# A change to a kernel

A Trainium2 kernel in Tile for eight cores. Each change is traced through the code before it is run; then its result is given, and at the end why.

## The inputs

From the reference program:

~~~python
D_MODEL = 1024
BATCH = 1
SEQ = 128
DEPTH = 1
DEC_BATCH = 1
DEC_SEQ = 256
PAST_LEN = 128
GRID_W = 64
NA_HEADS = 8
NA_HEAD_DIM = 64
NA_WIDTH = NA_HEADS * NA_HEAD_DIM
WIN_H_MAX = 8
WIN_W = 16
COL_BLOCK = 16
COL_SPAN = COL_BLOCK + WIN_W
CTX_Q_BLOCK = 128
FNET_GROUPS = 4
FNET_GROUP_DIM = 64
FNET_WIDTH = FNET_GROUPS * FNET_GROUP_DIM
CONV_WIDTH = 256
CONV_KERNEL = 31
N_BRANCH = 3
IN_COLS = 3 * NA_WIDTH + FNET_WIDTH + 2 * CONV_WIDTH + N_BRANCH * D_MODEL
N_MOD = 6
MOE_GROUPS = 4
EXPERTS_PER_GROUP = 8
N_EXPERTS = MOE_GROUPS * EXPERTS_PER_GROUP
EXPERT_TOPK = 2
EXPERT_HIDDEN = 256
EPS = 1e-6
NEG_INF = -1e30
kernel_name = 'hybrid_na_fnet_conv_hmoe_diffusion_step'
_drawn_inputs = setup_float32
def setup_float32(seed: int = 0) -> dict:
    key = jax.random.key(0)
    ks = iter(jax.random.split(key, 40))
    def nrm(shape, scale):
        return jax.random.normal(next(ks), shape, jnp.float32) * scale
    d = D_MODEL
    return {
        'x_prompt': nrm((BATCH, SEQ, d), 1.0),
        'x_sample': nrm((DEC_BATCH, DEC_SEQ, d), 1.0),
        'cache_k': nrm((DEC_BATCH, DEPTH, NA_HEADS, PAST_LEN, NA_HEAD_DIM), 1.0),
        'cache_v': nrm((DEC_BATCH, DEPTH, NA_HEADS, PAST_LEN, NA_HEAD_DIM), 1.0),
        'c': nrm((DEC_BATCH, d), 1.0),
        'c_ctx': nrm((d,), 1.0),
        'w_mod': nrm((DEPTH, d, N_MOD * d), 0.5 * d ** -0.5),
        'b_mod': nrm((DEPTH, N_MOD * d), 0.02),
        'norm1_g': 1.0 + nrm((DEPTH, d), 0.05),
        'w_in': nrm((DEPTH, d, IN_COLS), d ** -0.5),
        'rpb': nrm((DEPTH, NA_HEADS, 2 * WIN_H_MAX - 1, 2 * WIN_W - 1), 0.1),
        'w_attn_o': nrm((DEPTH, NA_WIDTH, d), NA_WIDTH ** -0.5),
        'w_fnet': nrm((DEPTH, FNET_WIDTH, d), FNET_WIDTH ** -0.5),
        'conv_dw': nrm((DEPTH, CONV_KERNEL, CONV_WIDTH), CONV_KERNEL ** -0.5),
        'conv_b': nrm((DEPTH, CONV_WIDTH), 0.02),
        'conv_ln_g': 1.0 + nrm((DEPTH, CONV_WIDTH), 0.05),
        'conv_ln_b': nrm((DEPTH, CONV_WIDTH), 0.02),
        'w_conv_o': nrm((DEPTH, CONV_WIDTH, d), CONV_WIDTH ** -0.5),
        'w_out': nrm((DEPTH, d, d), d ** -0.5),
        'norm2_g': 1.0 + nrm((DEPTH, d), 0.05),
        'w_group': nrm((DEPTH, d, MOE_GROUPS), d ** -0.5),
        'b_group': nrm((DEPTH, MOE_GROUPS), 0.01),
        'w_router': nrm((DEPTH, d, N_EXPERTS), d ** -0.5),
        'b_router': nrm((DEPTH, N_EXPERTS), 0.01),
        'w1': nrm((DEPTH, N_EXPERTS, d, EXPERT_HIDDEN), d ** -0.5),
        'w3': nrm((DEPTH, N_EXPERTS, d, EXPERT_HIDDEN), d ** -0.5),
        'w2': nrm((DEPTH, N_EXPERTS, EXPERT_HIDDEN, d), EXPERT_HIDDEN ** -0.5),
        'final_g': 1.0 + nrm((d,), 0.05),
    }
def setup_float32(seed=0):
    import zlib
    import numpy as np
    out = dict(_drawn_inputs(seed))
    spreads = {}
    factors = {'cache_k': 3.934,
     'cache_v': 3.151,
     'rpb': 64.0,
     'conv_b': 8.0,
     'conv_ln_g': 6.199,
     'conv_ln_b': 8.0,
     'norm2_g': 2.68,
     'b_group': 8.0,
     'b_router': 8.0}
    for name, (base, spread) in spreads.items():
        noise = np.random.default_rng([zlib.crc32(name.encode()), seed]).standard_normal(out[name].shape)
        drawn = base * np.exp(spread * noise) if base else spread * noise
        out[name] = __import__('jax').numpy.asarray(drawn.astype(out[name].dtype))
    for name, factor in factors.items():
        out[name] = (out[name] * factor).astype(out[name].dtype)
    return out
def setup_inputs():
    return {k: jnp.asarray(v).astype(jnp.bfloat16) for k, v in setup_float32(0).items()}
~~~

## The kernel

This version passes the check below. Parts that the changes do not touch are left out, as marked.

~~~python
import numpy as np
import ml_dtypes
from concourse import mybir
import concourse.bass as bass
BF = mybir.dt.bfloat16
F32 = mybir.dt.float32
HF = mybir.dt.float16
ALU = mybir.AluOpType
ACTF = mybir.ActivationFunctionType
AX = mybir.AxisListType
G8 = [list(range(8))]
ALL = ("core_a", "core_b", "hbm")
EPS = 1e-6
C = 64
def input_shard_spec():
    return {
        "cache_k": (None, None, ALL, None, None),
        "cache_v": (None, None, ALL, None, None),
        "c": (None, ALL),
        "c_ctx": (ALL,),
        "w_mod": (None, ALL, None),
        "rpb": (None, ALL, None, None),
# ... lines 23 to 28 left out
def _constants():
    p = np.arange(128)
    ident = np.eye(128)
# ... lines 32 to 35 left out
    small = np.concatenate([ident, upper, upper + ident, stack, iota1, flip], axis=1)
# ... lines 37 to 52 left out
    return f(small), h(dft), h(d64), f(neg)
def bc(ap, n):
    return bass.AP(ap.tensor, ap.offset, [*[list(d) for d in ap.ap], [0, n]])
def kernel(tc, ins, outs):
    nc = tc.nc
    V, S, P, T, SP = nc.vector, nc.scalar, nc.gpsimd, nc.tensor, nc.sync
# ... lines 59 to 63 left out
    pid = nc.partition_id()
    with tc.tile_pool(name="sb", bufs=1) as sb, tc.tile_pool(name="ps", bufs=8, space=bass.MemoryType.PSUM) as psp:
        share = {
            "hall": "xt", "ry0": "hT", "ht": "junk", "yt0": "junk2", "w2_3": "wmod", "w2_2": "win",
        }
        def st(name, shape, dt=BF):
            return sb.tile(shape, dt, name=name, tag=share.get(name, name))
        def ps():
            return psp.tile([128, 512], F32, name="bank", tag="bank")
        def psh():
            return psp.tile([128, 1024], HF, name="bank", tag="bank")
        def psb():
            return psp.tile([128, 1024], BF, name="bank", tag="bank")
        queue = []
        hold = []
        AFTER = mybir.DependencyInfo(mybir.DependencyClass.Sync, mybir.DependencyReason.DATA)
        def ld(out, in_, depth=4, small=False):
            i = SP.dma_start(out=out, in_=in_)
            if small:
                return
            if hold:
                tc.add_manual_dep(i.ins, hold.pop().ins.name, AFTER)
            if len(queue) >= depth:
                tc.add_manual_dep(i.ins, queue[-depth].ins.name, AFTER)
            queue.append(i)
# ... lines 89 to 91 left out
        S.dma_start(out=cc_raw[:, 0:1], in_=ins["c_ctx"][:].rearrange("(p o) -> p o", o=1))
        S.dma_start(out=cc_raw[:, 1:2], in_=ins["c"][0].rearrange("(p o) -> p o", o=1))
# ... lines 94 to 97 left out
        ones1k = st("ones1k", [128, 1])
# ... lines 99 to 101 left out
        wmod = st("wmod", [128, 6144])
        for h in range(2):
            SP.dma_start(out=wmod[:, 1024 * h:1024 * h + 1024], in_=ins["w_mod"][0][:, 1024 * h:1024 * h + 1024])
        xt = st("xt", [128, 3, 1024])
        xs_v = ins["x_sample"][0].rearrange("(j p) d -> j p d", p=128)
        SP.dma_start(out=xt[:, 0, :], in_=ins["x_prompt"][0])
        SP.dma_start(out=xt[:, 1, :], in_=xs_v[0])
        SP.dma_start(out=xt[:, 2, :], in_=xs_v[1])
        small = st("small", [128, 608])
        S.dma_start(out=small[:], in_=small_d[:, :])
        ident, upper, upperi, stack, iota1, flip = (small[:, 0:128], small[:, 128:256], small[:, 256:384], small[:, 384:416], small[:, 416:480], small[:, 480:608])
        vecs = st("vecs", [56, 128])
        S.dma_start(out=vecs[0:48, :], in_=ins["b_mod"][0].rearrange("(b p) -> b p", p=128))
        S.dma_start(out=vecs[48:56, :], in_=ins["norm1_g"][0].rearrange("(b p) -> b p", p=128))
        win = st("win", [128, 8, 256])
        w_in = ins["w_in"][0]
        def load_win(lo, n, off):
            SP.dma_start(out=win[:, :, lo:lo + n], in_=w_in[:, bass.ds(off, n)].rearrange("(k p) n -> p k n", p=128))
        wac = st("wac", [128, 8, 64])
        SP.dma_start(out=wac[:, :, 0:32], in_=w_in[:, bass.ds(pid * 32 + 1792, 32)].rearrange("(k p) n -> p k n", p=128))
        SP.dma_start(out=wac[:, :, 32:64], in_=w_in[:, bass.ds(pid * 32 + 2048, 32)].rearrange("(k p) n -> p k n", p=128))
# ... lines 123 to 126 left out
        SP.dma_start(out=cdw[0:31, :], in_=ins["conv_dw"][0])
        ck = st("ck", [128, 64])
        SP.dma_start(out=ck[:], in_=ins["cache_k"][0, 0, 0])
        braw = st("braw", [64, 7, 64])
        rp = ins["rpb"][:, :, :, :]
        SP.dma_start(out=braw[:], in_=bass.AP(rp.tensor, rp.offset + 4 * 31 - 48, [[1, 64], [31, 7], [1, 64]]))
        neg = st("neg", [64, 64])
        SP.dma_start(out=neg[:], in_=neg_d[:, :])
# ... lines 135 to 137 left out
        SP.dma_start(out=vctx[:], in_=ins["cache_v"][0, 0, 0])
# ... lines 139 to 143 left out
        d64 = st("d64", [64, 64], HF)
        ld(d64[:], d64_d[bass.ds(pid % 2, 1), :, :].rearrange("o a b -> (o a) b"), small=True)
        lnv = st("lnv", [20, 128])
        lnl = ((0, 8, ins["norm2_g"][0]), (8, 16, ins["final_g"][:]), (16, 18, ins["conv_ln_g"][0]), (18, 20, ins["conv_ln_b"][0]))
        for h in range(2, 6):
            lo, hi, v = lnl[h - 2]
            ld(lnv[lo:hi, :], v.rearrange("(b p) -> b p", p=128), small=True)
            ld(wmod[:, 1024 * h:1024 * h + 1024], ins["w_mod"][0][:, 1024 * h:1024 * h + 1024])
        wgt = st("wgt", [128, 8, 384])
        for m in range(3):
            for h in range(2):
                ld(wgt[:, 4 * h:4 * h + 4, 128 * m:128 * m + 128], w_in[512 * h:512 * h + 512, bass.ds(pid * 128 + 2304 + 1024 * m, 128)].rearrange("(k p) n -> p k n", p=128))
        xo = st("xo", [48, 1024])
        wfc = st("wfc", [128, 4, 128])
        wo = st("wo", [128, 4, 128])
        wout = st("wout", [128, 1024])
        wr = st("wr", [128, 8, 36])
        rb = st("rb", [48, 36])
        cols = bass.ds(pid * 128, 128)
        for k in range(2):
            ld(wfc[:, k, :], ins["w_fnet"][0][:, cols].rearrange("(r k i) d -> k r i d", r=8, k=2)[k], small=True)
        w13 = [st(f"w13_{e}", [128, 8, 512]) for e in range(4)]
        quarters = []
        for e in range(4):
            for h in range(2):
                for lo, w in ((0, "w1"), (256, "w3")):
                    quarters.append((w13[e][:, 4 * h:4 * h + 4, lo:lo + 256], ins[w][0, e][512 * h:512 * h + 512].rearrange("(k p) f -> p k f", p=128)))
        def load_w13(n):
            for _ in range(n):
                ld(*quarters.pop(0))
        for k in range(4):
            ld(wo[:, k, :], ins["w_attn_o"][0][:, cols].rearrange("(r k i) d -> k r i d", r=8, k=4)[k], small=True)
        ld(wfc[:, 2:4, :], ins["w_conv_o"][0][:, cols].rearrange("(k p) d -> p k d", p=128), small=True)
        ld(wout[:], ins["w_out"][0][cols, :])
        load_w13(2)
        ld(xo[0:16, :], ins["x_prompt"][0][bass.ds(pid * 16, 16), :], small=True)
        ld(xo[16:48, :], ins["x_sample"][0].rearrange("(j p) d -> j p d", p=128)[:, bass.ds(pid * 16, 16), :], small=True)
        ld(wr[:, :, 0:4], ins["w_group"][0].rearrange("(k p) n -> p k n", p=128), small=True)
        ld(wr[:, :, 4:36], ins["w_router"][0].rearrange("(k p) n -> p k n", p=128), small=True)
        load_w13(1)
        ld(rb[:, 0:4], bass.AP(ins["b_group"][0].tensor, 0, [[0, 48], [1, 4]]), small=True)
        ld(rb[:, 4:36], bass.AP(ins["b_router"][0].tensor, 0, [[0, 48], [1, 32]]), small=True)
        load_w13(2)
        blk = {}
        def open_block(dsts):
            blk["ctx"] = tc.collective(replica_groups=G8, shared_outs=dsts, sems=len(dsts))
            blk["cc"] = blk["ctx"].__enter__()
            blk["sems"] = list(blk["cc"].sems)
        def close_block():
            blk["ctx"].__exit__(None, None, None)
        def send(dst, src, sizes, **kw):
            r = blk["sems"].pop(0)
            inc = blk["cc"].remote_dma_broadcast_einops(dst, src, remote_sem=r, sizes=sizes or None, **kw)
            blk["cc"].wait_inc(r, inc, acquire=[dst])
        def gather(dst, src, pat, **sizes):
            send(dst, src, sizes, repeat=pat)
        def a2a(dst, src, pat, **sizes):
            send(dst, src, sizes, rearrange=pat)
        jsi = lambda ap: ap.rearrange("p (j s i) -> p j s i", j=3, s=8)
        own = lambda ap: ap.rearrange("p s (j i) -> p j s i", j=3)
        r8 = lambda t: t[:, 0:384].rearrange("p (k t) -> p k t", k=8)
        r4 = lambda t: t[:, 0:192].rearrange("p (k t) -> p k t", k=4)
        rm1 = st("rm1", [128, 8, 32], F32)
        rf = st("rf", [128, 2, 384], HF)
        rz = st("rz", [128, 3, 256], HF)
        ro = st("ro", [128, 4, 384], HF)
        rm2 = st("rm2", [128, 8, 64], F32)
        rkv = st("rkv", [128, 8, 128])
        rws = [st(f"rw{h}", [128, 8, 192], HF) for h in range(2)]
        open_block([rm1[:], rz[:], rf[:], ro[:], rm2[:], rws[0][:], rws[1][:]])
# ... lines 214 to 216 left out
        P.memset(zs[:], 0.0)
        def warm(n, dep=None, w=256):
            d = wz[:] if dep is None else dep
            t = ps()
            for _ in range(n):
                T.matmul(t[0:1, 0:w], lhsT=d[:, 0:1], rhs=wz[0:d.shape[0], 0:w], start=True, stop=True)
# ... lines 223 to 225 left out
        sc = st("sc", [128, 2], HF)
# ... lines 227 to 237 left out
        junk = st("junk", [128, 1024])
        junk2 = st("junk2", [128, 1024])
        rstd = st("rstd", [128, 3], F32)
        identh = st("identh", [128, 128], HF)
        xh = st("xh", [128, 3, 1024], HF)
        def rstd_x(j):
            c1 = slice(j, j + 1)
            V.tensor_scalar(out=rstd[:, c1], in0=ss[:, c1], scalar1=1.0 / 1024, scalar2=EPS, op0=ALU.mult, op1=ALU.add)
            P.tensor_tensor(out=rstd[:, c1], in0=rstd[:, c1], in1=mhalf[:, c1], op=ALU.pow)
        def scale_x(j):
            V.tensor_scalar(out=xh[:, j, :], in0=xt[:, j, :], scalar1=rstd[:, j:j + 1], scalar2=None, op0=ALU.mult)
        V.scalar_tensor_tensor(out=junk2[:], in0=xt[:, 0, :], scalar=1.0, in1=xt[:, 0, :], op0=ALU.mult, op1=ALU.mult, accum_out=ss[:, 0:1])
# ... lines 250 to 252 left out
        V.scalar_tensor_tensor(out=junk2[:, 0:512], in0=xt[:, 2, 512:1024], scalar=1.0, in1=xt[:, 2, 512:1024], op0=ALU.mult, op1=ALU.mult, accum_out=ss[:, 2:3])
# ... lines 254 to 256 left out
        V.tensor_tensor(out=ss[:, 2:3], in0=ss[:, 2:3], in1=ss2[:], op=ALU.add)
# ... lines 258 to 262 left out
        bmod, g1 = vc[:, 0:48], vc[:, 48:56]
        md = st("md", [128, 32], F32)
        V.tensor_reduce(out=md[:], in_=rm1[:].rearrange("p r f -> p f r"), axis=AX.X, op=ALU.add)
        scale_x(1)
        mdb = st("mdb", [128, 16, 2], F32)
        V.tensor_tensor(out=mdb[:], in0=md[:].rearrange("p (b c) -> p b c", c=2), in1=bc(bmod[:, 0:16], 2), op=ALU.add)
        scale_x(2)
        A1 = st("A1", [128, 8, 2], F32)
        V.scalar_tensor_tensor(out=A1[:], in0=mdb[:, 8:16, :], scalar=1.0, in1=bc(g1, 2), op0=ALU.add, op1=ALU.mult)
        hT = st("hT", [128, 8, 384], HF)
# ... lines 273 to 275 left out
        for kt in range(8):
# ... lines 277 to 280 left out
        def hmod(kt, c, sl, x):
            if kt >= 5:
                S.activation(hT[:, kt, sl], x, ACTF.Identity, bias=mdb[:, kt, c:c + 1], scale=A1[:, kt, c:c + 1])
            else:
                V.tensor_scalar(out=hT[:, kt, sl], in0=x, scalar1=A1[:, kt, c:c + 1], scalar2=mdb[:, kt, c:c + 1], op0=ALU.mult, op1=ALU.add)
        for kt in korder:
# ... lines 287 to 292 left out
        for kt in korder:
# ... lines 294 to 300 left out
        for n, kt in enumerate(korder):
# ... lines 302 to 306 left out
        for n, kt in enumerate(korder):
# ... lines 308 to 325 left out
        V.scalar_tensor_tensor(out=zall[:], in0=tg[:], scalar=1.0, in1=pa[0:32, 0:384], op0=ALU.add, op1=ALU.mult)
# ... lines 327 to 332 left out
        def vu(j):
            lo = 64 if j == 0 else 128
            t = ps()
            for kt in range(8):
                T.matmul(t[:, 0:256 - lo], lhsT=hT[:, kt, 128 * j:128 * j + 128], rhs=win[:, kt, lo:256], start=kt == 0, stop=kt == 7)
            pvu.append(t)
# ... lines 339 to 348 left out
        rs = st("rs", [128, 3], F32)
# ... lines 350 to 366 left out
        szt = st("szt", [128, 96], HF)
        V.tensor_copy(szt[:], pzt[:, 0:96])
        gather(rz[:], szt[:], "R p (j c) -> S p j (R c)", j=3)
        vu(1)
        vu(2)
        kv0 = st("kv0", [128, 128])
        v0 = st("v0", [128, 64], HF)
        vtok = st("vtok", [128, 2, 64], HF)
        uf = st("uf", [128, 3, 64], HF)
        V.tensor_copy(uf[:, 0, :], pvu[0][:, 128:192])
        S.copy(v0[:], pvu[0][:, 64:128])
        def norm(j):
            n = 128 if j == 0 else 384
            V.reciprocal(rs[:, j:j + 1], sm[:, j:j + 1])
            V.tensor_scalar(out=pn[:, j, 0:n], in0=pe[:, j, 0:n], scalar1=rs[:, j:j + 1], scalar2=None, op0=ALU.mult)
# ... lines 382 to 400 left out
        tf = st("tf", [64, 2, 384], HF)
        V.tensor_scalar(out=tf[:, :, 128:384], in0=pf2[0:64, 0:512].rearrange("p (a b) -> p a b", a=2), scalar1=1.0 / 128, scalar2=None, op0=ALU.mult)
        S.activation(tf[:, :, 0:128], pf[0:64, 0:256].rearrange("p (a b) -> p a b", a=2), ACTF.Copy, scale=1.0 / np.sqrt(128 * 64))
        sg = st("sg", [128, 3, 384], HF)
        def gate(m):
            pgt = ps()
            for kt in range(8):
                T.matmul(pgt[:, 0:384], lhsT=wgt[:, kt, 128 * m:128 * m + 128], rhs=hT[:, kt, :], start=kt == 0, stop=kt == 7)
            S.activation(sg[:, m, :], pgt[:, 0:384], ACTF.Tanh, scale=0.5)
        pln = psb()
        T.transpose(pln[:, 0:20], lnv[:], ident[0:20, 0:20])
        lnh = st("lnh", [128, 4], F32)
# ... lines 413 to 415 left out
        g2, gf = vc2[:, 0:8], vc2[:, 8:16]
# ... lines 417 to 422 left out
            V.bn_aggr(out=zmv[:, j, :], in_=zst[:, j, :])
        V.tensor_scalar(out=zr[:], in0=zmv[:, :, 1], scalar1=EPS, scalar2=None, op0=ALU.add)
        P.tensor_tensor(out=zr[:], in0=zr[:], in1=mhalf[:], op=ALU.pow)
        po = ps()
        vk = [vtok[:, 0, :], vtok[:, 1, :], vctx[:]]
        for j in (1, 2):
            for k in range(3):
                T.matmul(po[0:64, 128 * j:128 * j + 128], lhsT=vk[k], rhs=pTs[:, pslots[(j, k)], :], start=k == 0, stop=k == 2)
        T.matmul(po[0:64, 0:128], lhsT=v0[:], rhs=pTs[:, pslots[(0, 0)], :], start=True, stop=True)
        so = st("so", [64, 384], HF)
        S.copy(so[:], po[0:64, 0:384])
        gather(ro[:], so[:], "R (k i) t -> S (R i) k t", i=16)
        pz = ps()
        T.matmul(pz[0:32, 0:384], lhsT=d64[:, 0:32], rhs=tf[:, 0, :], start=True, stop=False)
        T.matmul(pz[0:32, 0:384], lhsT=d64[:, 32:64], rhs=tf[:, 1, :], start=False, stop=True)
        sf = st("sf", [32, 384], HF)
        S.copy(sf[:], pz[0:32, 0:384])
        gather(rf[:], sf[:], "R (k i) t -> S (R i) k t", i=16)
        gate(0)
        gate(1)
        def proj(w, k0, nk, rhs):
            t = ps()
            for k in range(nk):
                T.matmul(t[:, 0:384], lhsT=w[:, k0 + k, :], rhs=rhs[:, k, :], start=k == 0, stop=k == nk - 1)
            return t
        def gated(m, pr):
            t = st(f"mg{m}", [128, 384], HF)
            V.scalar_tensor_tensor(out=t[:], in0=sg[:, m, :], scalar=1.0, in1=pr[:, 0:384], op0=ALU.add, op1=ALU.mult)
            return t
# ... lines 452 to 455 left out
        for k in range(2):
            for j in range(3):
                T.transpose(pzb[k][:, 128 * j:128 * j + 128], zc[:, j, 128 * k:128 * k + 128], identh[:])
        pof = proj(wfc, 0, 2, rf)
        zh = st("zh", [128, 2, 384], HF)
        zt = st("zt", [128, 2, 384], HF)
        zn = st("zn", [128, 2, 384], HF)
        def zlin(k):
            V.tensor_scalar(out=zh[:, k, :], in0=pzb[k][:, 0:384], scalar1=lnh[:, k:k + 1], scalar2=lnh[:, 2 + k:3 + k], op0=ALU.mult, op1=ALU.add)
        def ztanh(k):
            S.activation(zt[:, k, :], pzb[k][:, 0:384], ACTF.Tanh, bias=lnh[:, 2 + k:3 + k], scale=lnh[:, k:k + 1])
        ztanh(0)
        zlin(1)
        ztanh(1)
        zlin(0)
        mg1 = gated(1, pof)
        gate(2)
        for k in (0, 1):
            V.scalar_tensor_tensor(out=zn[:, k, :], in0=zt[:, k, :], scalar=1.0, in1=zh[:, k, :], op0=ALU.add, op1=ALU.mult)
        poa = proj(wo, 0, 4, ro)
        poc = proj(wfc, 2, 2, zn)
        mg0 = gated(0, poa)
        V.tensor_tensor(out=mg0[:], in0=mg0[:], in1=mg1[:], op=ALU.add)
        pm2 = ps()
        for b in range(16, 48):
            T.matmul(pm2[:, 2 * (b - 16):2 * (b - 16) + 2], lhsT=wmod[:, 128 * b:128 * b + 128], rhs=sc[:], start=True, stop=True)
        m2 = st("m2", [128, 64], F32)
        S.activation(m2[:], pm2[:, 0:64], ACTF.Copy, scale=0.5)
        gather(rm2[:], m2[:], "R p f -> S p R f")
        mg2 = gated(2, poc)
        mg = st("mg", [128, 384], HF)
        V.tensor_tensor(out=mg[:], in0=mg2[:], in1=mg0[:], op=ALU.add)
# ... lines 488 to 494 left out
                if d1 == 0:
                    evict = evict_
            a2a(rws[h][:], sw[:].rearrange("p s d t -> p s (d t)"), "R p S f -> S p R f")
        md2 = st("md2", [128, 64], F32)
        V.tensor_reduce(out=md2[:], in_=rm2[:].rearrange("p r f -> p f r"), axis=AX.X, op=ALU.add)
        mdb2 = st("mdb2", [128, 32, 2], F32)
        V.tensor_tensor(out=mdb2[:], in0=md2[:].rearrange("p (b c) -> p b c", c=2), in1=bc(bmod[:, 16:48], 2), op=ALU.add)
        A2 = st("A2", [128, 8, 2], F32)
        V.scalar_tensor_tensor(out=A2[:], in0=mdb2[:, 16:24, :], scalar=1.0, in1=bc(g2, 2), op0=ALU.add, op1=ALU.mult)
        S.copy(kv0[:], pvu[0][:, 0:128])
        close_block()
        iotah = st("iotah", [128, C], HF)
        V.tensor_copy(iotah[:], iota1)
        hold.append(evict)
        warm(12, mg[:])
        load_w13(9)
        pxo = psb()
        for kt in range(8):
            T.transpose(pxo[:, 48 * kt:48 * kt + 48], xo[:, 128 * kt:128 * kt + 128], ident[0:48, 0:48])
        def expand(name, src, dt=F32, f=1.0):
            t = st(name, [128, 8, 48], dt)
            S.activation(t[:, :, 0:16], bc(src[:, :, 0], 16), ACTF.Copy, scale=f)
            S.activation(t[:, :, 16:48], bc(src[:, :, 1], 32), ACTF.Copy, scale=f)
            return t
        B2x = expand("B2x", mdb2[:, 8:16, :], HF)
        xoT = st("xoT", [128, 8, 48])
        S.copy(xoT[:], pxo[:, 0:384].rearrange("p (k t) -> p k t", k=8))
        M2x = expand("M2x", mdb2[:, 0:8, :], f=0.5)
        A2x = expand("A2x", A2[:])
        pB = psh()
        for kt in range(8):
            T.transpose(pB[0:48, 128 * kt:128 * kt + 128], B2x[:, kt, :], identh[:])
        prb = ps()
        for kt in range(8):
# ... lines 529 to 532 left out
        V.tensor_tensor(out=rbt[:], in0=prb[0:48, 0:36], in1=rb[:], op=ALU.add)
        x2 = st("x2", [128, 8, 48], F32)
        xa = st("xa", [128, 8, 48], HF)
        sq2 = st("sq2", [128, 8, 48])
# ... lines 537 to 539 left out
        pys = []
        for h in range(2):
            py = ps()
            pys.append(py)
            for r in range(8):
                T.matmul(py[:, 0:192], lhsT=identh[:], rhs=rws[h][:, r, :], start=r == 0, stop=r == 7)
        for h in range(2):
            sl = slice(4 * h, 4 * h + 4)
            V.tensor_tensor(out=x2[:, sl], in0=r4(pys[h]), in1=M2x[:, sl], op=ALU.mult)
            V.tensor_tensor(out=x2[:, sl], in0=x2[:, sl], in1=xoT[:, sl], op=ALU.add)
            S.activation(sq2[:, sl], x2[:, sl], ACTF.Square)
            V.tensor_tensor(out=xa[:, sl], in0=x2[:, sl], in1=A2x[:, sl], op=ALU.mult)
            for kt in range(4 * h, 4 * h + 4):
                T.matmul(pss2[0:48, 0:1], lhsT=sq2[:, kt, :], rhs=ones1k[:], start=kt == 0, stop=kt == 7)
            for kt in range(4 * h, 4 * h + 4):
                T.matmul(plg[0:48, 0:36], lhsT=xa[:, kt, :], rhs=wr[:, kt, :], start=kt == 0, stop=kt == 7)
            for kt in range(4 * h, 4 * h + 4):
                T.transpose(pht[0:48, 128 * kt:128 * kt + 128], xa[:, kt, :], identh[:])
        def rstd_from(name, t, n=48):
            r = st(name, [n, 1], F32)
            V.tensor_scalar(out=r[:], in0=t[0:n, 0:1], scalar1=EPS, scalar2=None, op0=ALU.add)
            P.tensor_tensor(out=r[:], in0=r[:], in1=mhalf[0:n, 0:1], op=ALU.pow)
            return r
        r2 = rstd_from("r2", pss2)
        call = st("call", [128, 3, 4], F32)
        mem = st("mem", [128, 3, 4], HF)
        hall = st("hall", [128, 2, 3, 512], HF)
        rys = [st("ry0", [128, 8, 256]), st("ry1", [128, 8, 128])]
        yalls = [st("yall0", [128, 2, 1024]), st("yall1", [128, 1, 1024])]
        open_block([mem[:], hall[:, 0], call[:], hall[:, 1], rys[0][:], rys[1][:], yalls[0][:], yalls[1][:], rkv[:]])
        warm(22, xa[:, 7, :])
        lg = st("lg", [48, 36], F32)
        V.scalar_tensor_tensor(out=lg[:], in0=plg[0:48, 0:36], scalar=r2[:], in1=rbt[:], op0=ALU.mult, op1=ALU.add)
        ht = st("ht", [48, 1024], HF)
# ... lines 574 to 576 left out
        V.tensor_reduce(out=gm[:, 0:1], in_=lg[:, 0:4], axis=AX.X, op=ALU.max)
        oh = st("oh", [48, 4], F32)
        V.tensor_scalar(out=oh[:], in0=lg[:, 0:4], scalar1=gm[:, 0:1], scalar2=-1e30, op0=ALU.is_lt, op1=ALU.mult)
        elm = st("elm", [48, 32], F32)
        V.tensor_tensor(out=elm[:].rearrange("p (a b) -> p a b", a=4), in0=lg[:, 4:36].rearrange("p (a b) -> p a b", a=4), in1=bc(oh[:], 8), op=ALU.add)
        mx = st("mx", [48, 8], F32)
        V.max(out=mx[:], in_=elm[:])
        msk = st("msk", [48, 32], HF)
        V.tensor_scalar(out=msk[:], in0=elm[:], scalar1=mx[:, 1:2], scalar2=None, op0=ALU.is_ge)
        a2a(mem[:], msk[:].rearrange("p (s f) -> p s f", s=8), "R (j i) S f -> S (R i) j f", i=16)
        V.tensor_tensor(out=ht[:, 0:512], in0=ht[:, 0:512], in1=B2t[:, 0:512], op=ALU.add)
# ... lines 588 to 591 left out
        V.tensor_scalar(out=nm1[:], in0=mx[:, 0:1], scalar1=-1.0, scalar2=None, op0=ALU.mult)
        V.tensor_scalar(out=gm[:, 1:2], in0=gm[:, 0:1], scalar1=-1.0, scalar2=None, op0=ALU.mult)
# ... lines 594 to 600 left out
        V.scalar_tensor_tensor(out=cbm[:], in0=msk[:], scalar=1.0, in1=ex[:], op0=ALU.mult, op1=ALU.mult, accum_out=s2[:])
        V.tensor_tensor(out=s2[:], in0=s2[:], in1=sgm[:], op=ALU.mult)
# ... lines 603 to 617 left out
        V.scalar_tensor_tensor(out=pos[:], in0=ppos[:, 0:12], scalar=1.0, in1=mem[:].rearrange("p a b -> p (a b)"), op0=ALU.add, op1=ALU.mult)
# ... lines 619 to 622 left out
        def pairview(t, pr):
            a = t if isinstance(t, bass.AP) else t[:]
            return bass.AP(a.tensor, a.offset + 2 * pr, [list(a.ap[0]), [4, 3], [1, 2], [0, C]])
# ... lines 626 to 629 left out
        V.tensor_scalar(out=comb[:], in0=cbm[:], scalar1=s2[:], scalar2=None, op0=ALU.mult)
# ... lines 631 to 643 left out
        def up(pr, ph, dts):
            for dt in dts:
                for eo in range(2):
                    T.matmul(ph[64 * eo:64 * eo + 64, :], lhsT=xg[:, pr, dt, 64 * eo:64 * eo + 64], rhs=w13[2 * pr + eo][:, dt, :], start=dt == 0, stop=dt == 7)
        def silu(pr, ph):
            tt = st(f"tt{pr}", [128, 256], F32)
            hg = st(f"hg{pr}", [128, 256], F32)
            hid = st(f"hid{pr}", [128, 256])
            S.activation(tt[:], ph[:, 0:256], ACTF.Tanh, scale=0.5)
            V.scalar_tensor_tensor(out=hg[:], in0=tt[:], scalar=1.0, in1=ph[:, 0:256], op0=ALU.add, op1=ALU.mult)
            V.scalar_tensor_tensor(out=hid[:], in0=hg[:], scalar=0.5, in1=ph[:, 256:512], op0=ALU.mult, op1=ALU.mult)
            return hid
        def hid_t(pr, hid):
            hdT = st(f"hdT{pr}", [128, 2, 128])
            pt = psb()
            for k in range(2):
                T.transpose(pt[:, 128 * k:128 * k + 128], hid[:, 128 * k:128 * k + 128], ident)
            S.copy(hdT[:], pt[:, 0:256].rearrange("p (a b) -> p a b", a=2))
            return hdT
        ysb = st("ysb", [128, 2, 1024])
        def down(pr, hdT):
            for hf in range(2):
                t = ps()
                for k in range(2):
                    for eo in range(2):
                        T.matmul(t[64 * eo:64 * eo + 64, :], lhsT=hdT[:, k, 64 * eo:64 * eo + 64], rhs=w2[2 * pr + eo][:, k, 512 * hf:512 * hf + 512], start=k == 0, stop=k == 1)
                (S.copy if hf or pr == 0 else V.tensor_copy)(ysb[:, pr, 512 * hf:512 * hf + 512], t[:])
        PIECES = ((0, 2), (2, 3))
        sys = [st(f"sy{q}", [128, 8, 8, 16 * (hi - lo)]) for q, (lo, hi) in enumerate(PIECES)]
        accs = {}
        def scatter(q, pr, dts=range(8)):
            lo, hi = PIECES[q]
            n = 128 * (hi - lo)
            per = 512 // n
            if q not in accs:
                accs[q] = [ps() for _ in range(8 // per)]
            for dt in dts:
                c = n * (dt % per)
                T.matmul(accs[q][dt // per][:, c:c + n], lhsT=ysb[:, pr, 128 * dt:128 * dt + 128], rhs=swT[:, pr, :, lo:hi, :].rearrange("p r j i -> p r (j i)"), start=pr == 0 and dt % per == 0, stop=pr == 1, skip_group_check=True)
            if pr == 1 and dts[-1] == 7:
                for b, t in enumerate(accs[q]):
                    o = sys[q][:, :, per * b:per * b + per, :].rearrange("p s d t -> p d s t")
                    (S.copy if b % 2 else V.tensor_copy)(o, t[:].rearrange("p (d s t) -> p d s t", d=per, s=8))
                a2a(rys[q][:], sys[q][:].rearrange("p s d t -> p s (d t)"), "R p S f -> S p R f")
        M5x = expand("M5x", mdb2[:, 24:32, :])
# ... lines 689 to 700 left out
        SP.dma_start(out=outs[2][0, 0].rearrange("h (a b) d -> (h a) b d", a=16), in_=rkv[:, :, 0:64])
        SP.dma_start(out=outs[3][0, 0].rearrange("h (a b) d -> (h a) b d", a=16), in_=rkv[:, :, 64:128])
        up(1, ph1, range(6, 8))
        hid1 = silu(1, ph1)
        down(0, hd0)
        hd1 = hid_t(1, hid1)
        scatter(0, 0, range(4))
        down(1, hd1)
        scatter(0, 0, range(4, 8))
        scatter(0, 1)
        scatter(1, 0)
        scatter(1, 1)
        x3 = st("x3", [128, 8, 48], F32)
        yg = st("yg", [128, 8, 48], HF)
        sq3 = st("sq3", [128, 8, 48])
        ytok = outs[1][0].rearrange("(j p) d -> j p d", p=128)
        paccs = []
        for q, (lo, hi) in enumerate(PIECES):
            n = 16 * (hi - lo)
            pacc = ps()
            paccs.append(pacc)
            for r in range(8):
                T.matmul(pacc[:, 0:8 * n], lhsT=ident, rhs=rys[q][:, r, :], start=r == 0, stop=r == 7)
        for q, (lo, hi) in enumerate(PIECES):
            sl = slice(16 * lo, 16 * hi)
            n = 16 * (hi - lo)
            pacc = paccs[q]
            V.tensor_tensor(out=x3[:, :, sl], in0=pacc[:, 0:8 * n].rearrange("p (d t) -> p d t", d=8), in1=M5x[:, :, sl], op=ALU.mult)
            V.tensor_tensor(out=x3[:, :, sl], in0=x3[:, :, sl], in1=x2[:, :, sl], op=ALU.add)
            S.activation(sq3[:, :, sl], x3[:, :, sl], ACTF.Square)
            V.tensor_tensor(out=yg[:, :, sl], in0=x3[:, :, sl], in1=bc(gf, n), op=ALU.mult)
            pss3 = ps()
            for kt in range(8):
                T.matmul(pss3[0:n, 0:1], lhsT=sq3[:, kt, sl], rhs=ones1k[:], start=kt == 0, stop=kt == 7)
            r3 = rstd_from(f"r3_{q}", pss3, n)
            yt = st(f"yt{q}", [n, 1024])
            pyts = [psh(), psh()]
            for kt in range(8):
                T.transpose(pyts[kt // 4][0:n, 128 * (kt % 4):128 * (kt % 4) + 128], yg[:, kt, sl], identh[:])
            V.tensor_scalar(out=yt[:, 0:512], in0=pyts[0][0:n, 0:512], scalar1=r3[:], scalar2=None, op0=ALU.mult)
            S.activation(yt[:, 512:1024], pyts[1][0:n, 0:512], ACTF.Copy, scale=r3[:])
            gather(yalls[q][:], yt[:], "R (j i) f -> S (R i) j f", i=16)
        SP.dma_start(out=outs[0][0], in_=yalls[0][:, 0, :])
        S.dma_start(out=ytok[0], in_=yalls[0][:, 1, :])
        SP.dma_start(out=ytok[1][:, 0:512], in_=yalls[1][:, 0, 0:512])
        S.dma_start(out=ytok[1][:, 512:1024], in_=yalls[1][:, 0, 512:1024])
        close_block()
        order.__exit__(None, None, None)
~~~

## The check

Each version is built for the chip and then run in the instruction-level simulator with its race detector on. The run must end, and the outputs must be finite and agree with the reference within bounds. A version can fail by a data race, a semaphore race, a deadlock, NaN or inf, wrong values, a read of memory that it has not written, or a refusal by the build. The simulator fills memory that was never written with NaN and refuses most reads of bytes that still belong to an earlier tile. Tile gives a tile its slot at its first write; tiles of one tag take their slots in the order in which the code first writes them, while other ready work may be reordered; a deadlock over slots is found when the kernel is built.

## Change 1, to the kernel above

~~~diff
--- before.py
+++ after.py
@@ -64,7 +64,7 @@
     pid = nc.partition_id()
     with tc.tile_pool(name="sb", bufs=1) as sb, tc.tile_pool(name="ps", bufs=8, space=bass.MemoryType.PSUM) as psp:
         share = {
-            "hall": "xt", "ry0": "hT", "ht": "junk", "yt0": "junk2", "w2_3": "wmod", "w2_2": "win",
+            "hall": "xt", "ry0": "hT", "ht": "junk", "w2_3": "wmod", "w2_2": "win",
         }
         def st(name, shape, dt=BF):
             return sb.tile(shape, dt, name=name, tag=share.get(name, name))
@@ -144,15 +144,7 @@
         d64 = st("d64", [64, 64], HF)
         ld(d64[:], d64_d[bass.ds(pid % 2, 1), :, :].rearrange("o a b -> (o a) b"), small=True)
         lnv = st("lnv", [20, 128])
-        lnl = ((0, 8, ins["norm2_g"][0]), (8, 16, ins["final_g"][:]), (16, 18, ins["conv_ln_g"][0]), (18, 20, ins["conv_ln_b"][0]))
-        for h in range(2, 6):
-            lo, hi, v = lnl[h - 2]
-            ld(lnv[lo:hi, :], v.rearrange("(b p) -> b p", p=128), small=True)
-            ld(wmod[:, 1024 * h:1024 * h + 1024], ins["w_mod"][0][:, 1024 * h:1024 * h + 1024])
         wgt = st("wgt", [128, 8, 384])
-        for m in range(3):
-            for h in range(2):
-                ld(wgt[:, 4 * h:4 * h + 4, 128 * m:128 * m + 128], w_in[512 * h:512 * h + 512, bass.ds(pid * 128 + 2304 + 1024 * m, 128)].rearrange("(k p) n -> p k n", p=128))
         xo = st("xo", [48, 1024])
         wfc = st("wfc", [128, 4, 128])
         wo = st("wo", [128, 4, 128])
@@ -160,8 +152,6 @@
         wr = st("wr", [128, 8, 36])
         rb = st("rb", [48, 36])
         cols = bass.ds(pid * 128, 128)
-        for k in range(2):
-            ld(wfc[:, k, :], ins["w_fnet"][0][:, cols].rearrange("(r k i) d -> k r i d", r=8, k=2)[k], small=True)
         w13 = [st(f"w13_{e}", [128, 8, 512]) for e in range(4)]
         quarters = []
         for e in range(4):
@@ -171,16 +161,30 @@
         def load_w13(n):
             for _ in range(n):
                 ld(*quarters.pop(0))
+        def load_wgt(m, h):
+            ld(wgt[:, 4 * h:4 * h + 4, 128 * m:128 * m + 128], w_in[512 * h:512 * h + 512, bass.ds(pid * 128 + 2304 + 1024 * m, 128)].rearrange("(k p) n -> p k n", p=128))
+        for h in range(2):
+            load_wgt(0, h)
+        lnl = ((0, 8, ins["norm2_g"][0]), (8, 16, ins["final_g"][:]), (16, 18, ins["conv_ln_g"][0]), (18, 20, ins["conv_ln_b"][0]))
+        for h in range(2, 6):
+            lo, hi, v = lnl[h - 2]
+            ld(wmod[:, 1024 * h:1024 * h + 1024], ins["w_mod"][0][:, 1024 * h:1024 * h + 1024])
+            ld(lnv[lo:hi, :], v.rearrange("(b p) -> b p", p=128), small=True)
+        load_wgt(1, 0)
+        ld(xo[0:16, :], ins["x_prompt"][0][bass.ds(pid * 16, 16), :], small=True)
+        load_wgt(1, 1)
+        ld(xo[16:48, :], ins["x_sample"][0].rearrange("(j p) d -> j p d", p=128)[:, bass.ds(pid * 16, 16), :], small=True)
+        load_wgt(2, 0)
+        ld(wr[:, :, 0:4], ins["w_group"][0].rearrange("(k p) n -> p k n", p=128), small=True)
+        load_wgt(2, 1)
+        ld(wr[:, :, 4:36], ins["w_router"][0].rearrange("(k p) n -> p k n", p=128), small=True)
+        for k in range(2):
+            ld(wfc[:, k, :], ins["w_fnet"][0][:, cols].rearrange("(r k i) d -> k r i d", r=8, k=2)[k], small=True)
         for k in range(4):
             ld(wo[:, k, :], ins["w_attn_o"][0][:, cols].rearrange("(r k i) d -> k r i d", r=8, k=4)[k], small=True)
         ld(wfc[:, 2:4, :], ins["w_conv_o"][0][:, cols].rearrange("(k p) d -> p k d", p=128), small=True)
         ld(wout[:], ins["w_out"][0][cols, :])
         load_w13(2)
-        ld(xo[0:16, :], ins["x_prompt"][0][bass.ds(pid * 16, 16), :], small=True)
-        ld(xo[16:48, :], ins["x_sample"][0].rearrange("(j p) d -> j p d", p=128)[:, bass.ds(pid * 16, 16), :], small=True)
-        ld(wr[:, :, 0:4], ins["w_group"][0].rearrange("(k p) n -> p k n", p=128), small=True)
-        ld(wr[:, :, 4:36], ins["w_router"][0].rearrange("(k p) n -> p k n", p=128), small=True)
-        load_w13(1)
         ld(rb[:, 0:4], bass.AP(ins["b_group"][0].tensor, 0, [[0, 48], [1, 4]]), small=True)
         ld(rb[:, 4:36], bass.AP(ins["b_router"][0].tensor, 0, [[0, 48], [1, 32]]), small=True)
         load_w13(2)
@@ -207,7 +211,7 @@
         rf = st("rf", [128, 2, 384], HF)
         rz = st("rz", [128, 3, 256], HF)
         ro = st("ro", [128, 4, 384], HF)
-        rm2 = st("rm2", [128, 8, 64], F32)
+        rm2 = st("rm2", [128, 8, 64], HF)
         rkv = st("rkv", [128, 8, 128])
         rws = [st(f"rw{h}", [128, 8, 192], HF) for h in range(2)]
         open_block([rm1[:], rz[:], rf[:], ro[:], rm2[:], rws[0][:], rws[1][:]])
@@ -367,8 +371,18 @@
         szt = st("szt", [128, 96], HF)
         V.tensor_copy(szt[:], pzt[:, 0:96])
         gather(rz[:], szt[:], "R p (j c) -> S p j (R c)", j=3)
+        sg = st("sg", [128, 3, 384], HF)
+        pgs = {}
+        def gate(m, kts=range(8)):
+            if m not in pgs:
+                pgs[m] = ps()
+            for kt in kts:
+                T.matmul(pgs[m][:, 0:384], lhsT=wgt[:, kt, 128 * m:128 * m + 128], rhs=hT[:, kt, :], start=kt == 0, stop=kt == 7)
+            if kts[-1] == 7:
+                S.activation(sg[:, m, :], pgs[m][:, 0:384], ACTF.Tanh, scale=0.5)
         vu(1)
         vu(2)
+        gate(0, range(3))
         kv0 = st("kv0", [128, 128])
         v0 = st("v0", [128, 64], HF)
         vtok = st("vtok", [128, 2, 64], HF)
@@ -401,12 +415,6 @@
         tf = st("tf", [64, 2, 384], HF)
         V.tensor_scalar(out=tf[:, :, 128:384], in0=pf2[0:64, 0:512].rearrange("p (a b) -> p a b", a=2), scalar1=1.0 / 128, scalar2=None, op0=ALU.mult)
         S.activation(tf[:, :, 0:128], pf[0:64, 0:256].rearrange("p (a b) -> p a b", a=2), ACTF.Copy, scale=1.0 / np.sqrt(128 * 64))
-        sg = st("sg", [128, 3, 384], HF)
-        def gate(m):
-            pgt = ps()
-            for kt in range(8):
-                T.matmul(pgt[:, 0:384], lhsT=wgt[:, kt, 128 * m:128 * m + 128], rhs=hT[:, kt, :], start=kt == 0, stop=kt == 7)
-            S.activation(sg[:, m, :], pgt[:, 0:384], ACTF.Tanh, scale=0.5)
         pln = psb()
         T.transpose(pln[:, 0:20], lnv[:], ident[0:20, 0:20])
         lnh = st("lnh", [128, 4], F32)
@@ -423,27 +431,43 @@
             V.bn_aggr(out=zmv[:, j, :], in_=zst[:, j, :])
         V.tensor_scalar(out=zr[:], in0=zmv[:, :, 1], scalar1=EPS, scalar2=None, op0=ALU.add)
         P.tensor_tensor(out=zr[:], in0=zr[:], in1=mhalf[:], op=ALU.pow)
+        pm2 = ps()
+        def mod2(bs):
+            for b in bs:
+                T.matmul(pm2[:, 2 * (b - 16):2 * (b - 16) + 2], lhsT=wmod[:, 128 * b:128 * b + 128], rhs=sc[:], start=True, stop=True)
+        m2 = st("m2", [128, 64], HF)
         po = ps()
         vk = [vtok[:, 0, :], vtok[:, 1, :], vctx[:]]
+        mod2(range(16, 26))
         for j in (1, 2):
             for k in range(3):
                 T.matmul(po[0:64, 128 * j:128 * j + 128], lhsT=vk[k], rhs=pTs[:, pslots[(j, k)], :], start=k == 0, stop=k == 2)
+            if j == 1:
+                mod2(range(26, 38))
         T.matmul(po[0:64, 0:128], lhsT=v0[:], rhs=pTs[:, pslots[(0, 0)], :], start=True, stop=True)
+        mod2(range(38, 48))
         so = st("so", [64, 384], HF)
         S.copy(so[:], po[0:64, 0:384])
         gather(ro[:], so[:], "R (k i) t -> S (R i) k t", i=16)
+        S.activation(m2[:], pm2[:, 0:64], ACTF.Copy, scale=0.5)
+        gather(rm2[:], m2[:], "R p f -> S p R f")
         pz = ps()
         T.matmul(pz[0:32, 0:384], lhsT=d64[:, 0:32], rhs=tf[:, 0, :], start=True, stop=False)
         T.matmul(pz[0:32, 0:384], lhsT=d64[:, 32:64], rhs=tf[:, 1, :], start=False, stop=True)
         sf = st("sf", [32, 384], HF)
         S.copy(sf[:], pz[0:32, 0:384])
         gather(rf[:], sf[:], "R (k i) t -> S (R i) k t", i=16)
-        gate(0)
-        gate(1)
+        gate(0, range(3, 8))
+        gate(1, range(4))
         def proj(w, k0, nk, rhs):
             t = ps()
             for k in range(nk):
                 T.matmul(t[:, 0:384], lhsT=w[:, k0 + k, :], rhs=rhs[:, k, :], start=k == 0, stop=k == nk - 1)
+            return t
+        def expand(name, src, dt=F32, f=1.0):
+            t = st(name, [128, 8, 48], dt)
+            S.activation(t[:, :, 0:16], bc(src[:, :, 0], 16), ACTF.Copy, scale=f)
+            S.activation(t[:, :, 16:48], bc(src[:, :, 1], 32), ACTF.Copy, scale=f)
             return t
         def gated(m, pr):
             t = st(f"mg{m}", [128, 384], HF)
@@ -456,7 +480,9 @@
         for k in range(2):
             for j in range(3):
                 T.transpose(pzb[k][:, 128 * j:128 * j + 128], zc[:, j, 128 * k:128 * k + 128], identh[:])
+        gate(1, range(4, 8))
         pof = proj(wfc, 0, 2, rf)
+        poa = proj(wo, 0, 4, ro)
         zh = st("zh", [128, 2, 384], HF)
         zt = st("zt", [128, 2, 384], HF)
         zn = st("zn", [128, 2, 384], HF)
@@ -468,20 +494,28 @@
         zlin(1)
         ztanh(1)
         zlin(0)
-        mg1 = gated(1, pof)
-        gate(2)
         for k in (0, 1):
             V.scalar_tensor_tensor(out=zn[:, k, :], in0=zt[:, k, :], scalar=1.0, in1=zh[:, k, :], op0=ALU.add, op1=ALU.mult)
-        poa = proj(wo, 0, 4, ro)
+        gate(2)
         poc = proj(wfc, 2, 2, zn)
+        pxo = psb()
+        for kt in range(8):
+            T.transpose(pxo[:, 48 * kt:48 * kt + 48], xo[:, 128 * kt:128 * kt + 128], ident[0:48, 0:48])
+        pmd = ps()
+        for r in range(8):
+            T.matmul(pmd[:, 0:64], lhsT=identh[:], rhs=rm2[:, r, :], start=r == 0, stop=r == 7)
+        mdb2 = st("mdb2", [128, 32, 2], F32)
+        V.tensor_tensor(out=mdb2[:], in0=pmd[:, 0:64].rearrange("p (b c) -> p b c", c=2), in1=bc(bmod[:, 16:48], 2), op=ALU.add)
+        A2 = st("A2", [128, 8, 2], F32)
+        V.scalar_tensor_tensor(out=A2[:], in0=mdb2[:, 16:24, :], scalar=1.0, in1=bc(g2, 2), op0=ALU.add, op1=ALU.mult)
+        mg1 = gated(1, pof)
         mg0 = gated(0, poa)
         V.tensor_tensor(out=mg0[:], in0=mg0[:], in1=mg1[:], op=ALU.add)
-        pm2 = ps()
-        for b in range(16, 48):
-            T.matmul(pm2[:, 2 * (b - 16):2 * (b - 16) + 2], lhsT=wmod[:, 128 * b:128 * b + 128], rhs=sc[:], start=True, stop=True)
-        m2 = st("m2", [128, 64], F32)
-        S.activation(m2[:], pm2[:, 0:64], ACTF.Copy, scale=0.5)
-        gather(rm2[:], m2[:], "R p f -> S p R f")
+        xoT = st("xoT", [128, 8, 48])
+        S.copy(xoT[:], pxo[:, 0:384].rearrange("p (k t) -> p k t", k=8))
+        B2x = expand("B2x", mdb2[:, 8:16, :], HF)
+        M2x = expand("M2x", mdb2[:, 0:8, :], f=0.5)
+        A2x = expand("A2x", A2[:])
         mg2 = gated(2, poc)
         mg = st("mg", [128, 384], HF)
         V.tensor_tensor(out=mg[:], in0=mg2[:], in1=mg0[:], op=ALU.add)
@@ -495,32 +529,13 @@
                 if d1 == 0:
                     evict = evict_
             a2a(rws[h][:], sw[:].rearrange("p s d t -> p s (d t)"), "R p S f -> S p R f")
-        md2 = st("md2", [128, 64], F32)
-        V.tensor_reduce(out=md2[:], in_=rm2[:].rearrange("p r f -> p f r"), axis=AX.X, op=ALU.add)
-        mdb2 = st("mdb2", [128, 32, 2], F32)
-        V.tensor_tensor(out=mdb2[:], in0=md2[:].rearrange("p (b c) -> p b c", c=2), in1=bc(bmod[:, 16:48], 2), op=ALU.add)
-        A2 = st("A2", [128, 8, 2], F32)
-        V.scalar_tensor_tensor(out=A2[:], in0=mdb2[:, 16:24, :], scalar=1.0, in1=bc(g2, 2), op0=ALU.add, op1=ALU.mult)
         S.copy(kv0[:], pvu[0][:, 0:128])
         close_block()
         iotah = st("iotah", [128, C], HF)
         V.tensor_copy(iotah[:], iota1)
         hold.append(evict)
         warm(12, mg[:])
-        load_w13(9)
-        pxo = psb()
-        for kt in range(8):
-            T.transpose(pxo[:, 48 * kt:48 * kt + 48], xo[:, 128 * kt:128 * kt + 128], ident[0:48, 0:48])
-        def expand(name, src, dt=F32, f=1.0):
-            t = st(name, [128, 8, 48], dt)
-            S.activation(t[:, :, 0:16], bc(src[:, :, 0], 16), ACTF.Copy, scale=f)
-            S.activation(t[:, :, 16:48], bc(src[:, :, 1], 32), ACTF.Copy, scale=f)
-            return t
-        B2x = expand("B2x", mdb2[:, 8:16, :], HF)
-        xoT = st("xoT", [128, 8, 48])
-        S.copy(xoT[:], pxo[:, 0:384].rearrange("p (k t) -> p k t", k=8))
-        M2x = expand("M2x", mdb2[:, 0:8, :], f=0.5)
-        A2x = expand("A2x", A2[:])
+        load_w13(10)
         pB = psh()
         for kt in range(8):
             T.transpose(pB[0:48, 128 * kt:128 * kt + 128], B2x[:, kt, :], identh[:])
@@ -543,12 +558,15 @@
             pys.append(py)
             for r in range(8):
                 T.matmul(py[:, 0:192], lhsT=identh[:], rhs=rws[h][:, r, :], start=r == 0, stop=r == 7)
+        hs = [slice(0, 4), slice(4, 8)]
         for h in range(2):
-            sl = slice(4 * h, 4 * h + 4)
-            V.tensor_tensor(out=x2[:, sl], in0=r4(pys[h]), in1=M2x[:, sl], op=ALU.mult)
-            V.tensor_tensor(out=x2[:, sl], in0=x2[:, sl], in1=xoT[:, sl], op=ALU.add)
-            S.activation(sq2[:, sl], x2[:, sl], ACTF.Square)
-            V.tensor_tensor(out=xa[:, sl], in0=x2[:, sl], in1=A2x[:, sl], op=ALU.mult)
+            V.tensor_tensor(out=x2[:, hs[h]], in0=r4(pys[h]), in1=M2x[:, hs[h]], op=ALU.mult)
+        for h in range(2):
+            V.tensor_tensor(out=x2[:, hs[h]], in0=x2[:, hs[h]], in1=xoT[:, hs[h]], op=ALU.add)
+            S.activation(sq2[:, hs[h]], x2[:, hs[h]], ACTF.Square)
+        for h in range(2):
+            V.tensor_tensor(out=xa[:, hs[h]], in0=x2[:, hs[h]], in1=A2x[:, hs[h]], op=ALU.mult)
+        for h in range(2):
             for kt in range(4 * h, 4 * h + 4):
                 T.matmul(pss2[0:48, 0:1], lhsT=sq2[:, kt, :], rhs=ones1k[:], start=kt == 0, stop=kt == 7)
             for kt in range(4 * h, 4 * h + 4):
@@ -564,9 +582,9 @@
         call = st("call", [128, 3, 4], F32)
         mem = st("mem", [128, 3, 4], HF)
         hall = st("hall", [128, 2, 3, 512], HF)
-        rys = [st("ry0", [128, 8, 256]), st("ry1", [128, 8, 128])]
-        yalls = [st("yall0", [128, 2, 1024]), st("yall1", [128, 1, 1024])]
-        open_block([mem[:], hall[:, 0], call[:], hall[:, 1], rys[0][:], rys[1][:], yalls[0][:], yalls[1][:], rkv[:]])
+        rys = [st(f"ry{q}", [128, 8, 128]) for q in range(3)]
+        yalls = [st(f"yall{q}", [128, 1, 1024]) for q in range(3)]
+        open_block([mem[:], hall[:, 0], call[:], hall[:, 1], *[t[:] for t in rys], *[t[:] for t in yalls], rkv[:]])
         warm(22, xa[:, 7, :])
         lg = st("lg", [48, 36], F32)
         V.scalar_tensor_tensor(out=lg[:], in0=plg[0:48, 0:36], scalar=r2[:], in1=rbt[:], op0=ALU.mult, op1=ALU.add)
@@ -668,7 +686,7 @@
                     for eo in range(2):
                         T.matmul(t[64 * eo:64 * eo + 64, :], lhsT=hdT[:, k, 64 * eo:64 * eo + 64], rhs=w2[2 * pr + eo][:, k, 512 * hf:512 * hf + 512], start=k == 0, stop=k == 1)
                 (S.copy if hf or pr == 0 else V.tensor_copy)(ysb[:, pr, 512 * hf:512 * hf + 512], t[:])
-        PIECES = ((0, 2), (2, 3))
+        PIECES = ((0, 1), (1, 2), (2, 3))
         sys = [st(f"sy{q}", [128, 8, 8, 16 * (hi - lo)]) for q, (lo, hi) in enumerate(PIECES)]
         accs = {}
         def scatter(q, pr, dts=range(8)):
@@ -704,45 +722,69 @@
         hid1 = silu(1, ph1)
         down(0, hd0)
         hd1 = hid_t(1, hid1)
-        scatter(0, 0, range(4))
+        for q in range(3):
+            scatter(q, 0, range(4))
         down(1, hd1)
-        scatter(0, 0, range(4, 8))
-        scatter(0, 1)
-        scatter(1, 0)
-        scatter(1, 1)
+        for q in range(3):
+            scatter(q, 0, range(4, 8))
+        for q in range(3):
+            scatter(q, 1)
         x3 = st("x3", [128, 8, 48], F32)
         yg = st("yg", [128, 8, 48], HF)
         sq3 = st("sq3", [128, 8, 48])
         ytok = outs[1][0].rearrange("(j p) d -> j p d", p=128)
-        paccs = []
-        for q, (lo, hi) in enumerate(PIECES):
-            n = 16 * (hi - lo)
-            pacc = ps()
-            paccs.append(pacc)
+        paccs, psss, pyts, r3s = {}, {}, {}, {}
+        yts = [st(f"yt{q}", [16, 1024]) for q in range(3)]
+        sls = [slice(16 * q, 16 * q + 16) for q in range(3)]
+        def gsum(q):
+            paccs[q] = ps()
             for r in range(8):
-                T.matmul(pacc[:, 0:8 * n], lhsT=ident, rhs=rys[q][:, r, :], start=r == 0, stop=r == 7)
-        for q, (lo, hi) in enumerate(PIECES):
-            sl = slice(16 * lo, 16 * hi)
-            n = 16 * (hi - lo)
-            pacc = paccs[q]
-            V.tensor_tensor(out=x3[:, :, sl], in0=pacc[:, 0:8 * n].rearrange("p (d t) -> p d t", d=8), in1=M5x[:, :, sl], op=ALU.mult)
+                T.matmul(paccs[q][:, 0:128], lhsT=ident, rhs=rys[q][:, r, :], start=r == 0, stop=r == 7)
+        def resid(q):
+            sl = sls[q]
+            V.tensor_tensor(out=x3[:, :, sl], in0=paccs[q][:, 0:128].rearrange("p (d t) -> p d t", d=8), in1=M5x[:, :, sl], op=ALU.mult)
             V.tensor_tensor(out=x3[:, :, sl], in0=x3[:, :, sl], in1=x2[:, :, sl], op=ALU.add)
             S.activation(sq3[:, :, sl], x3[:, :, sl], ACTF.Square)
-            V.tensor_tensor(out=yg[:, :, sl], in0=x3[:, :, sl], in1=bc(gf, n), op=ALU.mult)
-            pss3 = ps()
+        def gain(q):
+            V.tensor_tensor(out=yg[:, :, sls[q]], in0=x3[:, :, sls[q]], in1=bc(gf, 16), op=ALU.mult)
+        def stats(q):
+            psss[q] = ps()
             for kt in range(8):
-                T.matmul(pss3[0:n, 0:1], lhsT=sq3[:, kt, sl], rhs=ones1k[:], start=kt == 0, stop=kt == 7)
-            r3 = rstd_from(f"r3_{q}", pss3, n)
-            yt = st(f"yt{q}", [n, 1024])
-            pyts = [psh(), psh()]
+                T.matmul(psss[q][0:16, 0:1], lhsT=sq3[:, kt, sls[q]], rhs=ones1k[:], start=kt == 0, stop=kt == 7)
+        def turn(q):
+            pyts[q] = [psh(), psh()]
             for kt in range(8):
-                T.transpose(pyts[kt // 4][0:n, 128 * (kt % 4):128 * (kt % 4) + 128], yg[:, kt, sl], identh[:])
-            V.tensor_scalar(out=yt[:, 0:512], in0=pyts[0][0:n, 0:512], scalar1=r3[:], scalar2=None, op0=ALU.mult)
-            S.activation(yt[:, 512:1024], pyts[1][0:n, 0:512], ACTF.Copy, scale=r3[:])
-            gather(yalls[q][:], yt[:], "R (j i) f -> S (R i) j f", i=16)
+                T.transpose(pyts[q][kt // 4][0:16, 128 * (kt % 4):128 * (kt % 4) + 128], yg[:, kt, sls[q]], identh[:])
+        def finish(q):
+            V.tensor_scalar(out=yts[q][:, 0:512], in0=pyts[q][0][0:16, 0:512], scalar1=r3s[q][:], scalar2=None, op0=ALU.mult)
+            S.activation(yts[q][:, 512:1024], pyts[q][1][0:16, 0:512], ACTF.Copy, scale=r3s[q][:])
+            gather(yalls[q][:, 0, :], yts[q][:], "R i f -> S (R i) f")
+        def rs(q):
+            r3s[q] = rstd_from(f"r3_{q}", psss[q], 16)
+        gsum(0)
+        resid(0)
+        gain(0)
+        gsum(1)
+        resid(1)
+        stats(0)
+        rs(0)
+        gain(1)
+        turn(0)
+        gsum(2)
+        finish(0)
+        resid(2)
+        stats(1)
+        rs(1)
+        gain(2)
+        turn(1)
+        finish(1)
+        stats(2)
+        rs(2)
+        turn(2)
+        finish(2)
         SP.dma_start(out=outs[0][0], in_=yalls[0][:, 0, :])
-        S.dma_start(out=ytok[0], in_=yalls[0][:, 1, :])
-        SP.dma_start(out=ytok[1][:, 0:512], in_=yalls[1][:, 0, 0:512])
-        S.dma_start(out=ytok[1][:, 512:1024], in_=yalls[1][:, 0, 512:1024])
+        S.dma_start(out=ytok[0], in_=yalls[1][:, 0, :])
+        SP.dma_start(out=ytok[1][:, 0:512], in_=yalls[2][:, 0, 0:512])
+        S.dma_start(out=ytok[1][:, 512:1024], in_=yalls[2][:, 0, 512:1024])
         close_block()
         order.__exit__(None, None, None)
~~~

### Trace

1. The hunks in order:
 - The tag share loses `yt0`→`junk2`.
 - Loads of `wgt`, `wmod`, `lnv`, `xo`, `wr`, `wfc` are reordered; `load_w13` counts change.
 - `rm2` and `m2` go from F32 to HF.
 - `gate` takes a `kts` range, keeps its bank in `pgs`, and starts after `vu(2)`.
 - The `pm2` matmuls and the `rm2` gather move ahead of `rf`; `expand`, `poa`, `pxo`, `mdb2`, `A2` move up; the sum over ranks becomes a matmul into `pmd`.
 - The `x2`/`xa` loop is split.
 - `rys`, `yalls`, `sys`, `yts` become three pieces; the second block has 11 destinations.
 - `scatter` is interleaved over three pieces, and the tail becomes helpers, one called `rs`.

2. Loads. The removed `lnl` loop wrote `wmod` columns 2048 to 6143 for h=2..5; the new one writes the same ranges. `load_wgt(m, h)` is called for (0,0),(0,1),(1,0),(1,1),(2,0),(2,1), so all of `wgt` is written. `wfc` k=0,1 and 2:4, `wo` k=0..3, `xo` 0:16 and 16:48, `wr` 0:4 and 4:36, and `rb` all remain. `quarters` holds 4·2·2=16 entries. Before, the printed pops were 2+1+2+9=14; now 2+2+10=14. Any remaining pops lie in left-out lines and find the same list. All `st` calls precede the loads. `hold` is filled only after `evict` exists, as before.

3. Does the earlier `gate(0, range(3))` leave an accumulation broken? kt=0 has `start`, kt=7 has `stop`, and kt=3..7 run later on the same `pgs[0]`. Between them the matmuls write other tiles, each with its own bank. The Trainium skill states that `first_mm` clears bits only in its own 2 KiB bank, so the partial sum in `pgs[0]` survives. `kts[-1] == 7` runs the Tanh once: for gate 0 at range(3,8), gate 1 at range(4,8), gate 2 at the default. `hT` and `wgt` have their writers earlier.

4. Can eight banks run out? `pvu[0]` lives until `S.copy(kv0[:], ...)` near the block's end, as before. `pgs[0]` is the extra long-lived tile through the left-out attention lines 382 to 400, whose bank count is partly unseen. Printed tiles there are `pvu` 0..2, `pgs[0]`, `pf`, `pf2`, `pln`. Later, at `pm2`, `po`, `pz`: with `pvu[0]` and `pgs[0]` that makes 5, plus older tiles whose readers do not depend on later PE work.
 At `gate(2)`: `pvu[0]`, `pgs[1]`, two `pzb`, `pof`, `poa`, `pgs[2]` make 7. Then `poc` needs `zn`, whose readers of `pzb` are already issued, and `pgs[1]` has its Tanh earlier in code. At `pmd`: `pvu[0]`, `pof`, `poa`, `pgs[2]`, `poc`, `pxo`, `pmd` make 7. `pof` and `poa` are released by `gated`, which waits for nothing after `pmd`'s V work. No cycle appears in the printed lines.

5. `pm2`. `mod2` runs b=16..25, 26..37, 38..47: 32 blocks, columns 0 to 63. Each is a complete start/stop matmul on its own two columns, so clearing bits in the bank loses no data. `po` is another tile, hence another bank. The activation reads `pm2[:, 0:64]` after all 32. `wmod` is last read here, earlier than before, so `w2_3` on that tag waits for less.

6. `rm2` in HF. Source `m2` is HF [128,64], destination [128,8,64] HF, and the pattern "R p f -> S p R f" is unchanged. `send` pops the first remaining semaphore, and the same entry is passed to the broadcast and `wait_inc`; seven destinations, seven sends. The order ro, rm2, rf is identical on all cores, and `m2` needs only `wmod` and `sc`, so no core waits on a later step of another. `pmd` multiplies `identh` (HF) by `rm2` (HF), 64 columns, start at r=0, stop at r=7, into fp32. Half-precision rounding of eight partials is about 5e-4 relative each, finer than the bf16 inputs. The later `tensor_tensor` has one PSUM input and one SBUF input, as the Trainium skill requires.

7. Moved reads. `g2` is bound before `A2`. `bmod` exists. `pxo` reads `xo`, loaded in step 2, with `ident[0:48, 0:48]`. `expand` is defined before its first call, and `M5x` still finds it. `B2x`, `M2x`, `A2x` and `xoT` are written under the same names before `pB`, `x2` and `xa`. The split loop writes `x2` halves, then adds `xoT`, then writes `xa`; the PE loop reads after, with the same start and stop indices.

8. Does `def rs(q)` break `norm`, which reads `rs[:, j:j + 1]` through a closure? `rs` names the tile until the def executes in the tail. `norm` belongs to the attention softmax, feeding `pn` and then `pTs`, which `po` reads long before. A call after the tail's def would be meaningless, so the name is still the tile where it is used.

9. Space. `yt0..2` are 2048 bytes each, against one own tile before: +4096. `ry2` adds 2048 (`ry0` at 2048 fits `hT`'s 6144). `yalls` 6144 and `sys` 6144 are unchanged. `rm2` −1024, `md2` −256, `m2` −128. Net is under 5 KiB; the total cannot be formed from the printed lines.

10. `scatter`. n=128, per=4, two banks per piece. In the first three calls, dt=0..3 fill only bank 0 of each piece: 3 banks. `down(1)` takes 2, released by copies. dt=4..7 open the other three: 6 plus 2 is 8. In each bank dt%4==0 with pr=0 sets `start`; dt 1..3 find cleared bits and overwrite; pr=1 adds in all four column ranges. `dts[-1] == 7` with pr=1 evicts 512 columns as d=4, s=8, t=16 into `sys[q][:, :, 4b:4b+4, :]`. The flattened f is 8·16=128, matching `rys[q]`. The order pr=0 then pr=1 holds for every dt.

11. Second block. Destinations: mem, hall twice, call, ry three, yall three, rkv: 11, with `sems=len(dsts)`=11. Sends rise by one `a2a` and one `gather`, from 9 to 11. `gather(yalls[q][:, 0, :], yts[q][:], "R i f -> S (R i) f")` maps 8·16=128 partitions by 1024, the whole tile; only `[:, 0, :]` is passed where `t[:]` was registered, the same bytes. `ry0` reuses `hT`, last read in `gate(2)` of the first block.

12. Tail. Bank order: pacc0, pacc1, pss0, pyt0 twice, pacc2, pss1, pyt1 twice, pss2, pyt2 twice. The ninth needs pacc0, read by `resid(0)` far earlier; the tenth to twelfth need pacc1, pss0 and pyt0, read by `resid(1)`, `rs(0)` and `finish(0)`, all issued earlier. For each q, `resid`, `stats`, `rs`, `gain`, `turn` precede `finish`. `x3` slices are disjoint per q. Outputs: yall0 is the prompt, yall1 and yall2 are sample tiles 0 and 1, matching j=0,1,2.

13. Forecast: no fault follows from the printed lines. The riskiest new access is the half-open `pgs[0]` group held through the attention; it closes on `pgs[m] = ps()` giving it its own bank, and on its release depending only on printed PE and S work. The residue is the unseen bank use in lines 382 to 400. A pass is expected.

Verdict before the run: it passes the check (chance of passing: 84 in 100).

### Result

The version passed the check.

## Why change 1 passed

A near version read memory that it had not written, or went out of bounds:

~~~text
concourse.bass_interp.WorkerFailure: Worker process crashed during simulation: 1 (exit code 1), 2 (exit code 1), 3 (exit code 1), 4 (exit code 1), 6 (exit code 1), 8 (exit code 1)
Worker 1 raised RuntimeError: Attempt to read data for sbuf tensor w13_3_170 (id: 36) accessed memory that's partially uninitialized
(The other workers' errors are in this exception's `raised`, and on stderr.)
~~~

From that version to this one:

~~~diff
--- before.py
+++ after.py
@@ -536,5 +536,5 @@
         hold.append(evict)
         warm(12, mg[:])
-        load_w13(9)
+        load_w13(10)
         pB = psh()
         for kt in range(8):
~~~

The place where this change could most easily break is the weight-load count. `quarters` holds 4·2·2=16 entries, and `load_w13(n)` pops `n` of them. The change deletes `load_w13(1)` from the early loads and makes up for it by turning `load_w13(9)` into `load_w13(10)`. The printed pops are 2+1+2+9=14 before and 2+2+10=14 after, so the pops in lines left out, which the diff does not alter, still empty the list. `up` reads all of `w13[2 * pr + eo][:, dt, :]` for dt 0 to 7. A pass therefore needs all 16 entries, and the left-out lines must pop 2.

The near version kept `load_w13(9)`: 13 printed pops, 15 in all. The entry left over is the last, e=3, h=1, `"w3"`, that is `w13[3][:, 4:8, 256:512]`. Its message names `w13_3_170` as "partially uninitialized", which fits: three quarters of that tile written and one not. The message gives no instruction; the reader is likely an `up` matmul with `rhs=w13[2 * pr + eo][:, dt, :]`. The deciding rule is the check's own, that memory never written may as a rule not be read, together with the counts in the code.

On a chip. No chip run of this version is shown, and a pass in the simulator leaves that open.

The trace in hindsight. The forecast was right. Step 2 decided it: "2+1+2+9=14; now 2+2+10=14" over 16 entries is the count that the near version misses by one. Step 2 leaves the remaining two pops to left-out lines, and the run settles that they are there. Step 4 and the closing of step 13 on `pgs[0]` rest partly on the left-out attention lines; the pass settles that doubt for the build and the simulator. Step 9 rests on an unformed total, and the accepted build settles it. Step 13 ranked `pgs[0]` as riskiest, while the fault of the near version lay in the count that step 2 had closed.

To carry over. When a change moves loads that pop from a shared list, add up the pops before and after against each other and the list's length. A removed `load_w13(1)` must reappear elsewhere, or the last quarter stays unwritten.
